# A change to a kernel

A Trainium2 kernel in raw Bass. Each change is traced through the code before it is run; then its result is given, and at the end why.

## The inputs

From the reference program:

~~~python
D_MODEL = 4096
BATCH = 1
SEQ = 256
DEPTH = 1
HGRN_HEADS = 16
HGRN_KEY_DIM = 128
HGRN_VAL_DIM = 128
HGRN_KEY_WIDTH = HGRN_HEADS * HGRN_KEY_DIM
HGRN_VAL_WIDTH = HGRN_HEADS * HGRN_VAL_DIM
CHUNK = 64
CONV_WIDTH = 2048
CONV_GROUPS = 16
CONV_K = 3
SPLIT_SIZES = (
    HGRN_KEY_WIDTH,
    HGRN_KEY_WIDTH,
    HGRN_VAL_WIDTH,
    HGRN_VAL_WIDTH,
    CONV_WIDTH,
    CONV_WIDTH,
    CONV_WIDTH,
    CONV_WIDTH,
    D_MODEL,
    D_MODEL,
)
IN_COLS = sum(SPLIT_SIZES)
EPS = 1e-6
kernel_name = "hgrn2_shortconv_gated_hybrid"
_drawn_inputs = setup_inputs
def setup_inputs(seed: int = 0) -> dict:
    key = jax.random.key(seed)
    ks = jax.random.split(key, 12)
    f32 = jnp.float32
    x = jax.random.normal(ks[0], (BATCH, SEQ, D_MODEL), f32)
    norm_w = 1.0 + 0.02 * jax.random.normal(ks[1], (DEPTH, D_MODEL), f32)
    w_in = jax.random.normal(ks[2], (DEPTH, D_MODEL, IN_COLS), f32) * D_MODEL ** -0.5
    lb_logits = 0.5 * jax.random.normal(ks[3], (DEPTH + 1, HGRN_KEY_WIDTH), f32)
    hgrn_norm_w = 1.0 + 0.02 * jax.random.normal(ks[4], (DEPTH, HGRN_VAL_DIM), f32)
    conv_w = jax.random.normal(ks[5], (DEPTH, CONV_K, CONV_WIDTH), f32) * CONV_K ** -0.5
    w_branch_a = jax.random.normal(ks[6], (DEPTH, HGRN_VAL_WIDTH, D_MODEL), f32) * HGRN_VAL_WIDTH ** -0.5
    w_branch_b = jax.random.normal(ks[7], (DEPTH, CONV_WIDTH, D_MODEL), f32) * CONV_WIDTH ** -0.5
    gate_bias = 0.01 * jax.random.normal(ks[8], (DEPTH, 2, D_MODEL), f32)
    w_out = jax.random.normal(ks[9], (DEPTH, D_MODEL, D_MODEL), f32) * D_MODEL ** -0.5
    final_norm_w = 1.0 + 0.02 * jax.random.normal(ks[10], (D_MODEL,), f32)
    return {"x": x, "norm_w": norm_w, "w_in": w_in, "lb_logits": lb_logits,
            "hgrn_norm_w": hgrn_norm_w, "conv_w": conv_w, "w_branch_a": w_branch_a,
            "w_branch_b": w_branch_b, "gate_bias": gate_bias, "w_out": w_out,
            "final_norm_w": final_norm_w}
def setup_inputs(seed=0):
    import zlib
    import numpy as np
    out = dict(_drawn_inputs(seed))
    spreads = {}
    factors = {'norm_w': 3.142, 'hgrn_norm_w': 64.0, 'gate_bias': 25.331, 'final_norm_w': 8.137}
    for name, (base, spread) in spreads.items():
        noise = np.random.default_rng([zlib.crc32(name.encode()), seed]).standard_normal(out[name].shape)
        drawn = base * np.exp(spread * noise) if base else spread * noise
        out[name] = __import__('jax').numpy.asarray(drawn.astype(out[name].dtype))
    for name, factor in factors.items():
        out[name] = (out[name] * factor).astype(out[name].dtype)
    return out
~~~

## The kernel

This version passes the check below. Parts that the changes do not touch are left out, as marked.

~~~python
import concourse.bass as bass
from concourse import mybir
from contextlib import ExitStack
F32 = mybir.dt.float32
F32R = mybir.dt.float32r
U32 = mybir.dt.uint32
ALU = mybir.AluOpType
ACT = mybir.ActivationFunctionType
AX = mybir.AxisListType
P = 128
T = 256
D = 4096
KT = D // P
BW = 2048
KB = BW // P
GW = 256
OW = 512
KC = 2
RING = 4
CD, CB = KT // KC, KB // KC
NP = BW // GW
NM = D // OW
# ... lines 23 to 30 left out
BLOCK_QF, BLOCK_VG, BLOCK_CH, BLOCK_BG = slice(0, 2), slice(2, 4), slice(5, 7), slice(4, 8, 3)
# ... lines 32 to 34 left out
BRANCH = 2 * CD
MERGE = 2 * CD + 2 * CB
CONV_CHUNK = NP * BRANCH
MERGE_CHUNK = 2 * CONV_CHUNK
OUT_CHUNK = MERGE_CHUNK + NM * MERGE
CONV_GROUP = 2 * NP
MERGE_GROUP = 2 * CONV_GROUP
OUT_GROUP = MERGE_GROUP + 4 * NM
KH = KT // 2
N_SEVEN = 7
O_SEVEN = 6
M_BYTES = 33 * 1024
QRING = 11
# ... lines 48 to 51 left out
        self.units = []
        for kind in kinds:
# ... lines 54 to 56 left out
        self.first = [sum(sizes[:u]) for u in range(len(sizes))]
        self.blocks = sum(sizes)
        self.sevens = sevens
        self.last_seven = kinds.rindex("S")
    def last_block(self, slots):
        return max(m for m in range(self.blocks) if m % QRING in slots)
GATES = Plan("NNSNSNSNSNSNSNSN")
OUTPUT = Plan("NNNSNSNSNSNSNSNN")
TURNS = (0, 4, 1, 5, 2, 6, 3, 7)
# ... lines 66 to 71 stand in the diff
XR_COUNT = (96, 48, 192, 144, 240)
AHEAD_UNITS = 2
NORM_TILES = 4
NORM_AT = {4 + 3 * n: n for n in range(8)}
def build(nc, x, norm_w, w_in, lb_logits, hgrn_norm_w, conv_w, w_branch_a, w_branch_b,
          gate_bias, w_out, final_norm_w, out):
    ctx = ExitStack()
    with ctx:
        def sb(name, shape, dt=F32):
            return ctx.enter_context(nc.sbuf_tensor(name, shape, dt))
        def at(name, shape, offset, dt=F32):
            return nc.alloc_sbuf_tensor_at(name, shape, dt, offset=offset)
        def sem(name):
            return ctx.enter_context(nc.semaphore(name))
        base = (nc.sbuf_base + PERIOD - 1) // PERIOD * PERIOD
        region_u = base
        region_y = region_u + KT * 2 * T * 4
# ... lines 89 to 91 left out
        region_g = region_m + M_BYTES
        region_t = region_g + 2 * 2 * OW * 4
        region_end = region_t + 2 * (T + 2) * 4
        ctx.enter_context(nc.sbuf_tensor("arena", [P, (region_end - nc.sbuf_base + 3) // 4], F32))
# ... lines 96 to 105 left out
        QF = at("QF", [P, QRING, 2 * OW], region_w)
        RP = [at(f"RP{i}", [P, 4, OW], region_r + 2 * i * KC * OW * 4) for i in range(2)]
        WS = [QS[:, KC * i:KC * i + KC, :] for i in range(RING)]
        RAW = [RP[i // 2][:, i % 2 * KC:(i % 2 + 1) * KC, :] for i in range(RING)]
# ... lines 110 to 123 left out
        W2 = 2 * T
# ... lines 125 to 130 left out
        QR = at("QR", [P, 2, T], scr + 16 * T)
        AD = at("AD", [P, 4, P], scr + 24 * T)
        AO = at("AO", [P, 2, P], scr + 32 * T)
# ... lines 134 to 140 stand in the diff
        IDN = sb("IDN", [P, P])
        NW = sb("NW", [P, KT])
# ... lines 143 to 152 left out
        PS = [ctx.enter_context(nc.psum_tensor(f"PS{i}", [P, 2, OW], F32)) for i in range(2)]
        QL = ctx.enter_context(nc.psum_tensor("QL", [P, 4, 512], F32))
# ... lines 155 to 159 left out
        raw_loaded = [sem(f"raw_loaded{i}") for i in range(RING)]
        hi_ready = sem("hi_ready")
        lo_ready = sem("lo_ready")
        w_used = sem("w_used")
        drained = sem("drained")
# ... lines 165 to 187 left out
        v_ready = sem("v_ready")
        t_sum = sem("t_sum")
        t_hi = sem("t_hi")
        t_ready = sem("t_ready")
        block_used = sem("block_used")
        conv_read = sem("conv_read")
# ... lines 194 to 199 stand in the diff
        h_done = sem("h_done")
        fq_turned = sem("fq_turned")
# ... lines 202 to 204 left out
        conv_turned = sem("conv_turned")
# ... lines 206 to 212 left out
        y_ready = sem("y_ready")
# ... lines 214 to 231 left out
            return ST[:, 12 + b:13 + b]
        def pair(t):
# ... lines 234 to 239 stand in the diff
            return [(first, head, 0)] + ([(0, count - head, head)] if count > head else [])
        block = ctx.enter_context(nc.Block())
        @block.sync
        def _(sp):
            sp.dma_start(VEC0[:, :], norm_w.rearrange("a (k p) -> (a k) p", p=P)).then_inc(gain_loaded, 16)
# ... lines 245 to 249 left out
            def load_pair(blocks, i, c, chunk, free=True):
                s = c % RING
                src = w_in[0][rows(c), 0:8 * BW].rearrange("(k p) (g c) -> p k g c", p=P, c=BW)
                src = src[:, :, blocks, bass.ds((i + 1) * GW - GW, GW)]
                if free:
                    sp.wait_ge(lo_ready, chunk - (RING - 1))
                dst = RAW[s][:, :, :].rearrange("p k (g c) -> p k g c", g=2)
                for k in range(KC):
                    sp.dma_start(dst[:, k, :, :], src[:, k, :, :]).then_inc(raw_loaded[s], 16)
            def load_wide(w, col, c, chunk):
                s = c % RING
                sp.wait_ge(lo_ready, chunk - (RING - 1))
                src = w[rows(c), bass.ds(col, OW)]
# ... lines 263 to 267 left out
            def branch(i, kinds, chunk0, first=False):
                for n, blocks in enumerate(kinds):
                    for c in range(CD):
                        if first and n == 0:
                            if c in X_WITH:
                                load_x(X_WITH[c])
                            if c == CD - 1:
                                load_vectors()
                        load_pair(blocks, i, c, chunk0 + BRANCH * i + n * CD + c,
                                  free=not (first and n == 0 and c < RING))
# ... lines 278 to 285 stand in the diff
                sp.wait_ge(lo_ready, chunk - (RING - 1))
                sp.dma_start(RAW[s][:, :, :], src[:, :, bass.ds((i + 1) * OW - OW, OW)]).then_inc(raw_loaded[s], 16 * KC)
# ... lines 288 to 293 stand in the diff
                        sp.wait_ge(merged, i)
                        sp.dma_start(M_DRAM[bass.ds(i + 1 - 2, 1)].rearrange("o p b c -> p (o b) c"), GA[:, :, :]).then_inc(spilled, 16)
                    if u == 9:
                        if first:
                            sp.wait_ge(y_ready, 2 * NP)
# ... lines 299 to 318 left out
            def load_output(k, col, c, chunk):
                s = c % RING
                sp.wait_ge(lo_ready, chunk - (RING - 1))
                src = w_out[0][k * P:(k + 1) * P, col:col + 2 * OW].rearrange("p (g c) -> p g c", c=OW)
# ... lines 323 to 354 left out
        def _(pool):
# ... lines 356 to 364 left out
            for n, m in enumerate(LEVELS[:6]):
                v = MASK[:, n * 64:(n + 1) * 64].rearrange("p (j r) -> p j r", r=m)
                pool.affine_select(out=v, in_=v, compare_op=ALU.is_ge, fill=0.0, base=0,
                                   pattern=[[-2 * m, 64 // m], [0, m]], channel_multiplier=1).then_inc(consts, 1)
# ... lines 369 to 374 stand in the diff
            act.activation(ST[:, 19:20], EPT[:, :], ACT.Sqrt)
            def hi(chunk, s, free=True):
                act.wait_ge(raw_loaded[s], (chunk - s) * (16 * KC // RING) + 16 * KC)
                if free:
                    act.wait_ge(w_used, chunk - (RING - 1))
                act.activation(WS[s][:, :, 0:OW], RAW[s][:, :, :], ACT.Copy).then_inc(hi_ready, 1)
# ... lines 381 to 404 left out
            def gates(i):
                for h in range(2):
                    one = bass.ds(i * 2 + h, 1)
                    act.activation(PRE[:, h * T:(h + 1) * T], SF[:, h * T:(h + 1) * T], ACT.Identity,
                                   scale=OMLB[:, one], bias=LB[:, one])
                act.drain()
                act.activation(K[:, :], PRE[:, :], ACT.Copy, scale=-1.0, bias=1.0).then_inc(gate_f, 1)
# ... lines 412 to 419 left out
            def branch(i, chunk0, a=None, first=False, is_conv=False, norm=False, scaled=False, last=False):
                for slot in range(SLOTS):
# ... lines 422 to 453 left out
                    if is_conv and slot == 15:
                        act.wait_ge(w_used, chunk0 + BRANCH * i + 2 * CD)
                        act.wait_ge(drained, CONV_GROUP + 2 * i + 1)
# ... lines 457 to 459 left out
            branch(0, 0, first=True)
            with act.Fori(1, NP) as i:
# ... lines 462 to 474 stand in the diff
                    act.wait_ge(raw_loaded[t], (chunk - s) * (16 * KC // RING) + 16 * KC)
                block_free(used, n + 2)
                for q, count, done in runs(n, 3):
                    op = act.activation(QS[:, q:q + count, 0:OW], RP[s // 2][:, 1 + done:1 + done + count, :], ACT.Copy)
                op.then_inc(hi_ready, 2)
                for m in range(2):
                    act.wait_ge(t_sum, sums + (2 * n_th + m + 1))
# ... lines 482 to 487 stand in the diff
                act.wait_ge(raw_loaded[s], (chunk - s) * (16 * KC // RING) + 16 * KC)
                block_free(used, n + 1)
# ... lines 490 to 502 stand in the diff
                            plain(plan, chunk0, used, u, h)
            def next_hi(plan, chunk0, used, c):
                n = plan.last_block((2 * c, 2 * c + 1))
                if n < plan.blocks - 1:
                    act.wait_ge(block_used, used + (n + 1))
# ... lines 508 to 521 stand in the diff
                        act.wait_ge(drained, group + 2)
                        act.activation(GA[:, :, :], GA[:, :, :], ACT.Sigmoid).then_inc(merge_gate, 1)
                        act.activation(GB[:, :, :], GB[:, :, :], ACT.Sigmoid).then_inc(merge_gate, 1)
# ... lines 525 to 528 left out
            def turned_hi(n):
                act.wait_ge(m_turned, n + 1)
                if n in (0, 2):
                    first, count = HALF_PAIRS[n // 2]
# ... lines 533 to 538 left out
            def output_hi(half):
                first, count = HALF_PAIRS[half]
# ... lines 541 to 553 left out
                                       accum_out=SSQ[:, b, n + g:n + g + 1]).then_inc(h_sq, 1)
            n_s = 0
# ... lines 556 to 563 stand in the diff
                        turned_hi(NM - 1)
                    n_th = 0
                    for u, (unit, _) in enumerate(OUTPUT.units):
# ... lines 567 to 581 left out
                    held = (p, n, (GA, GB))
                    n_s += 1
                else:
# ... lines 585 to 589 left out
                    held = (p, n, (GA,))
# ... lines 591 to 601 left out
        def _(dve):
            def after():
                dve.drain()
# ... lines 605 to 617 left out
            def lo(chunk, s):
                dve.wait_ge(hi_ready, chunk + 1)
                dve.tensor_tensor(WS[s][:, :, OW:2 * OW], RAW[s][:, :, :], WS[s][:, :, 0:OW],
                                  ALU.subtract).then_inc(lo_ready, 1)
# ... lines 622 to 780 left out
            def attention(a, slot):
# ... lines 782 to 803 left out
                if slot == 14:
                    dve.wait_ge(o_turned, a + 1)
                    ys = Y[:, bass.ds(a * 2, 2), :]
                    dve.tensor_scalar(O[:, :], SS[:, :], HW0, None, ALU.mult)
                    after()
# ... lines 809 to 824 stand in the diff
                            acc = CK[:, t, :]
                            if j == 0:
                                dve.tensor_scalar(acc, UP[:, t, j:T + j], tap, None, ALU.mult)
                            else:
                                dve.scalar_tensor_tensor(acc, UP[:, t, j:T + j], tap, acc, ALU.mult, ALU.add)
# ... lines 830 to 836 stand in the diff
                    dve.tensor_tensor(ys[:, :, T:2 * T], CK[:, :, :], ys[:, :, 0:T], ALU.subtract).then_inc(y_ready, 1)
                    after()
# ... lines 839 to 842 left out
            def branch(i, chunk0, a=None, first=False, is_conv=False, conv_of=None, norm=False, unscaled=False, last=False):
                for slot in range(SLOTS):
# ... lines 845 to 860 left out
                    if first and slot == 10:
                        lower_bounds()
# ... lines 863 to 869 stand in the diff
                    if conv_of is not None and 2 <= slot < 5:
                        convolve(conv_of, slot - 2, SC[1], SC[0])
                    if slot == 7:
                        after()
                        dve.wait_ge(w_used, chunk0 + BRANCH * i + CD)
# ... lines 875 to 895 left out
                    if slot == 15:
# ... lines 897 to 907 left out
                        else:
                            scaled(VG, PS[1]).then_inc(drained, 1)
                        after()
            branch(0, 0, first=True)
            with dve.Fori(1, NP) as i:
# ... lines 913 to 938 stand in the diff
                                           QS[:, q:q + count, 0:OW], ALU.subtract)
                op.then_inc(lo_ready, 2)
                for m in range(2):
                    dve.wait_ge(t_hi, sums_at + (2 * n_th + m + 1))
# ... lines 943 to 946 left out
            def plain(plan, chunk0, u, h):
                c = 2 * u + h
                chunk, n, s = chunk0 + c, plan.first[u] + 2 * h, c % RING
                dve.wait_ge(hi_ready, chunk + 1)
                for q, count, done in runs(n, 2):
# ... lines 952 to 963 stand in the diff
                dve.tensor_tensor(TMP[:, :], c, GB[:, 0, :], ALU.add)
                after()
                dve.tensor_tensor(GB[:, 1, :], d, TMP[:, :], ALU.add).then_inc(drained, 1)
# ... lines 967 to 981 left out
            def merge(i, first=False, last=False):
                chunk = MERGE_CHUNK + MERGE * i
                n_th = 0
                for u, (kind, _) in enumerate(GATES.units):
# ... lines 986 to 998 stand in the diff
                    if c == 2:
                        gates_late(i)
# ... lines 1001 to 1027 left out
            def finish_scale(p, n, tiles):
                after()
                for g, tile in enumerate(tiles):
                    cols = slice((n + g) * OW, (n + g + 1) * OW)
                    fw = FW[p % 2][:, g * OW:(g + 1) * OW].unsqueeze(1).broadcast_to([P, 2, OW])
                    op = dve.tensor_tensor(H[:, :, cols], tile[:, :, :], fw, ALU.mult)
                op.then_inc(h_done, 1)
# ... lines 1035 to 1041 stand in the diff
                dve.tensor_tensor(GA[:, 0, :], e, TMP[:, :], ALU.subtract)
                after()
# ... lines 1044 to 1050 stand in the diff
                after()
            n_s = 0
            n_sq = 0
# ... lines 1054 to 1061 stand in the diff
                            continue
                        if unit == "S":
# ... lines 1064 to 1081 left out
                    held = (p, n, (GA, GB))
                    n_s += 1
                    n_sq += 4
                else:
# ... lines 1086 to 1098 left out
                    held = (p, n, (GA,))
# ... lines 1100 to 1124 left out
        def _(pe):
# ... lines 1126 to 1193 left out
            def turn_conv(a, factor, u):
                pe.wait_ge(drained, CONV_GROUP + 2 * a + 2)
                blocks = [(h, b) for h in range(2) for b in range(2)]
                for g, (h, b) in enumerate(blocks):
                    pe.transpose(factor[:, g * P:(g + 1) * P], CF[:, b, h * P:(h + 1) * P], IDN[:, :])
                turn(u, [CSG[:, b, h * P:(h + 1) * P] for h, b in blocks], conv_turned)
# ... lines 1200 to 1223 left out
            def branch(i, chunk0, group0, a=None, first=False, is_conv=False, conv_of=None, norm=False):
                def between(c):
                    if a is not None:
                        attention(a, c)
                    if first and c == CD + 1:
                        turn_vectors()
                    if not is_conv and c == FQ_AT:
                        turn_fq(i, first)
                    if conv_of is not None and c == CONV_AT:
                        turn_conv(conv_of, SC[1], SC[0])
                    if norm and c == CONV_AT:
                        pe.wait_ge(rms_ready, 1)
                        pe.matmul(OB[:, 0:T], ONES[:, :], DG[:, :], start=True, stop=True).then_inc(rms_spread, 1)
                for n in range(2):
                    group(chunk0 + BRANCH * i, n * CD, CD, U, 0, n, group0 + 2 * i + n, between,
                          free=not first, x_first=first and n == 0, normed=norm and n == 1)
            branch(0, 0, 0, first=True)
            with pe.Fori(1, NP) as i:
# ... lines 1242 to 1249 stand in the diff
                pe.matmul(bank, top, w[:, OW:2 * OW], start=False, stop=False)
                return pe.matmul(bank, low, w[:, 0:OW], start=False, stop=stop)
            def halves_of(k, b):
# ... lines 1253 to 1259 stand in the diff
                for m in range(4):
# ... lines 1261 to 1268 stand in the diff
                    if final and m == 1:
                        op.then_inc(front_done, 1)
                    elif final and m == 3:
                        op.then_inc(w_used, 2 * CD)
                    elif final and m == 2:
                        op.then_inc(block_used, 3)
                    elif first and m == 2:
                        op.then_inc(block_used, 3)
                    elif not by_columns or m == 3:
                        op.then_inc(block_used, 1)
            def seven(plan, chunk0, sums, u, j, n_th, s1):
                chunk, n = chunk0 + 2 * u, plan.first[u]
                start, stop = n_th == 0, n_th == plan.sevens - 1
                pe.wait_ge(lo_ready, chunk + 2)
                three(PS[0][:, 0, :], *halves_of(j, 0), n, start, stop).then_inc(block_used, 1)
                three(QL[:, 0, :], *summed(2, j), n + 1, False, False).then_inc(block_used, 1)
                three(QL[:, 2, :], *halves_of(KH + j, 0), n + 2, False, False).then_inc(block_used, 1)
                pe.wait_ge(t_ready, sums + (2 * n_th + 1))
                three(PS[1][:, 1, :], *s1, n + 3, start, stop).then_inc(block_used, 1)
                three(PS[1][:, 0, :], *summed(1, j), n + 4, start, stop).then_inc(block_used, 1)
# ... lines 1289 to 1311 stand in the diff
                        n = TURN_AT[c - 2 * CD]
                        if n < NM - 1:
                            if n == 0:
                                pe.wait_ge(drained, MERGE_GROUP + 4 * i + 2)
                            if n in (2, 4):
                                pe.wait_ge(m_ready, n)
                                pe.wait_ge(v_sums, 1 + n // 2)
                            if n == NM - 2:
                                pe.wait_ge(drained, OUT_GROUP - 1)
                            pe.wait_ge(m_back[n % 3], n // 3 * 16 + 16)
                            turn_merged(n, MB[n % 3], turn_banks(n))
                gates(i, first)
                chunk0, g = MERGE_CHUNK + MERGE * i, MERGE_GROUP + 4 * i
# ... lines 1325 to 1331 left out
            n_s = 0
            for p, (kind, _, at_chunk, group_at) in enumerate(OUT_PARTS[:-1]):
                chunk = OUT_CHUNK + at_chunk
                if n_s == 2:
                    pe.wait_ge(half_drained, n_s)
                else:
                    pe.wait_ge(drained, OUT_GROUP + group_at - 1)
                if kind == "P":
                    for c in range(CD):
# ... lines 1341 to 1347 stand in the diff
                        pe.wait_ge(m_ready, max(NM - 2, TURNS.index(j // 4) + 1, TURNS.index((j + KH) // 4) + 1))
                    if unit == "S":
                        if n_th == 0:
                            pe.wait_ge(v_ready, 3)
                            pe.wait_ge(drained, OUT_GROUP + group_at)
                            if p == 0:
                                pe.wait_ge(m_ready, NM)
# ... lines 1355 to 1361 stand in the diff
                        turn_merged(NM - 1, GA, turn_banks(NM - 1))
                n_s += 1
            chunk0 = OUT_CHUNK + CD * (NM - 1)
            pe.wait_ge(drained, OUT_GROUP + NM - 2)
# ... lines 1366 to 1391 left out
~~~

## The check

Each version is built for the chip and then run in the instruction-level simulator with its race detector on. The run must end, and the outputs must be finite and agree with the reference within bounds. A version can fail by a data race, a semaphore race, a deadlock, NaN or inf, wrong values, a read of memory that it has not written, or a refusal by the build. The simulator fills memory that was never written with NaN and refuses most reads of bytes that still belong to an earlier tile.

## Change 1, to the kernel above

~~~diff
--- before.py
+++ after.py
@@ -66,6 +66,8 @@
 TURN_AT = {3: 0, 5: 1, 8: 2, 10: 3, 13: 4, 14: 5, 15: 6}
 HALF_PAIRS = ((0, 4), (4, 2))
 GATE_BLOCKS = GATES.blocks - 1
+FIRST_SEVEN = 3
+CONVS = NP - FIRST_SEVEN
 OUT_BLOCKS = OUTPUT.blocks - 1
 OUT_PARTS = (("S", 0, 0, 0), ("P", 2, 32, 2), ("S", 3, 48, 3), ("S", 5, 80, 5), ("P", 7, 112, 7))
 X_PLACES = ((11, 15, 19, 23, 27, 31), (6, 11, 16, 21, 26, 31))
@@ -134,7 +136,10 @@
         O = at("O", [P, W2], scr + 36 * T)
         O2 = at("O2", [P, W2], scr + 44 * T)
         GA, GB = [at(n, [P, 2, OW], region_g + i * 2 * OW * 4) for i, n in enumerate(("GA", "GB"))]
-        CF, CSG, CSF, CK = [at(n, [P, 2, T], region_g + 4 * W2 * i) for i, n in enumerate(("CF", "CSG", "CSF", "CK"))]
+        CF, CSF = GA[:, :, 0:T], GA[:, :, T:2 * T]
+        CSG, CK = GB[:, :, 0:T], GB[:, :, T:2 * T]
+        TX = at("TX", [P, 2, OW], region_y + (2 * KB - 2) * 2 * T * 4)
+        SIG = TX[:, 0, :].rearrange("p (b c) -> p b c", b=2)
         UP = at("UP", [P, 2, T + 2], region_t)
         TMP = at("TMP", [P, OW], region_t)
         MASK = sb("MASK", [P, 6 * 64])
@@ -194,6 +199,10 @@
         spilled = sem("spilled")
         m_back = [sem(f"m_back{i}") for i in range(3)]
         a_out = sem("a_out")
+        front_out = sem("front_out")
+        back_out = sem("back_out")
+        front_summed = sem("front_summed")
+        gate_sig = sem("gate_sig")
         front_done = sem("front_done")
         half_drained = sem("half_drained")
         h_ready = sem("h_ready")
@@ -234,6 +243,10 @@
             return t[:, :].rearrange("p (t n) -> p t n", t=2)
         def turn_banks(n):
             return (PS[0][:, 0, :], PS[0][:, 1, :]) if n >= NM - 2 else [QL[:, 2 * (n % 2) + j, :] for j in range(2)]
+        def used_at(product):
+            return GATE_BLOCKS * product
+        def sums_at(product):
+            return 2 * N_SEVEN * product
         def runs(first, count):
             first %= QRING
             head = min(count, QRING - first)
@@ -278,8 +291,31 @@
             branch(0, (BLOCK_QF, BLOCK_VG), 0, first=True)
             with sp.Fori(1, NP) as i:
                 branch(i, (BLOCK_QF, BLOCK_VG), 0)
-            with sp.Fori(0, NP) as i:
+            with sp.Fori(0, FIRST_SEVEN) as i:
                 branch(i, (BLOCK_BG, BLOCK_CH), CONV_CHUNK)
+            def load_conv(i, k, c, chunk, sum_done):
+                s = c % RING
+                src = w_in[0][k * P:(k + 1) * P, 0:8 * BW].rearrange("p (g c) -> p g c", c=BW)
+                for g, blocks in enumerate((BLOCK_BG, BLOCK_CH)):
+                    if g == 0 and sum_done is not None:
+                        sp.wait_ge(t_sum, sum_done)
+                    if g == 1 or sum_done is None:
+                        sp.wait_ge(lo_ready, chunk - (RING - 1))
+                    dst = RAW[s][:, g, :].rearrange("p (a c) -> p a c", a=2)
+                    sp.dma_start(dst, src[:, blocks, bass.ds((i + 1) * GW - GW, GW)]).then_inc(raw_loaded[s], 16)
+            def conv_seven(i, first=False):
+                chunk, sums = CONV_CHUNK + BRANCH * i, sums_at(i - FIRST_SEVEN)
+                n_th = 0
+                for u, (kind, j) in enumerate(GATES.units):
+                    sum_done = sums - 1 if u == 0 and not first else None
+                    if u >= 2 and GATES.units[u - 2][0] == "S":
+                        n_th += 1
+                        sum_done = sums + (2 * n_th - 1)
+                    for h in range(2):
+                        load_conv(i, j + KH * h, 2 * u + h, chunk + 2 * u + h, None if sum_done is None else sum_done + h)
+            conv_seven(FIRST_SEVEN, first=True)
+            with sp.Fori(FIRST_SEVEN + 1, NP) as i:
+                conv_seven(i)
             def load_gates(i, k, c, chunk):
                 s = c % RING
                 src = w_in[0][k * P:(k + 1) * P, G_A:G_A + 2 * D].rearrange("p (g c) -> p g c", c=D)
@@ -288,6 +324,8 @@
             def merge(i, first=False, last=False):
                 chunk = MERGE_CHUNK + MERGE * i
                 for u, (_, j) in enumerate(GATES.units):
+                    if first and u == 0:
+                        sp.wait_ge(t_sum, sums_at(CONVS))
                     for h in range(2):
                         load_gates(i, j + KH * h, 2 * u + h, chunk + 2 * u + h)
                     if u == 5 and not first:
@@ -369,6 +407,30 @@
                 pool.wait_ge(consts, 7 + 2 * n)
                 pool.affine_select(out=v, in_=v, compare_op=ALU.is_ge, fill=0.0, base=m - 1,
                                    pattern=[[2 * m, 64 // m], [0, m]], channel_multiplier=-1).then_inc(consts, 1)
+            def weight_sums(i, u, n_th):
+                chunk, n = CONV_CHUNK + BRANCH * i + 2 * u, GATES.first[u]
+                s = 2 * u % RING
+                w12, w11, w22, w21 = [RP[s // 2][:, q, :] for q in range(4)]
+                sums = [QF[:, (n + 3 + q) % QRING, OW:2 * OW] for q in range(4)]
+                for t in (s, s + 1):
+                    pool.wait_ge(raw_loaded[t], (chunk - s) * (16 * KC // RING) + 16 * KC)
+                for q, (x, y) in enumerate(((w11, w12), (w22, w12), (sums[0], w22), (sums[2], w21))):
+                    pool.wait_ge(block_used, used_at(i - FIRST_SEVEN) + (n + 3 + q - QRING + 1))
+                    op = pool.tensor_tensor(sums[q], x, y, ALU.add)
+                    if q == 1 or q == 3:
+                        op.then_inc(t_sum, 1)
+                    if q in (1, 2):
+                        pool.drain()
+            def conv_seven(i):
+                n_th = 0
+                for u, (kind, _) in enumerate(GATES.units):
+                    if kind == "S":
+                        weight_sums(i, u, n_th)
+                        n_th += 1
+            pool.wait_ge(v_ready, 1)
+            conv_seven(FIRST_SEVEN)
+            with pool.Fori(FIRST_SEVEN + 1, NP) as i:
+                conv_seven(i)
         @block.scalar
         def _(act):
             act.wait_ge(consts, EPS_WRITTEN)
@@ -462,13 +524,11 @@
                 branch(i, 0, a=i - 1)
             branch(0, CONV_CHUNK, a=NP - 1, is_conv=True, scaled=True)
             branch(1, CONV_CHUNK, is_conv=True, norm=True)
-            with act.Fori(2, NP - 1) as i:
-                branch(i, CONV_CHUNK, is_conv=True)
-            branch(NP - 1, CONV_CHUNK, is_conv=True, last=True)
+            branch(2, CONV_CHUNK, is_conv=True, last=True)
             def block_free(used, n):
                 if n >= QRING:
                     act.wait_ge(block_used, used + (n - QRING + 1))
-            def seven(plan, chunk0, used, sums, u, n_th):
+            def seven(plan, chunk0, used, sums, u, n_th, conv_of=None):
                 chunk, n = chunk0 + 2 * u, plan.first[u]
                 s = 2 * u % RING
                 for t in (s, s + 1):
@@ -482,6 +542,10 @@
                     for q, count, _ in runs(n + 3 + 2 * m, 2):
                         op = act.activation(QS[:, q:q + count, 0:OW], QF[:, q:q + count, OW:2 * OW], ACT.Copy)
                     op.then_inc(t_hi, 1)
+                    if conv_of is not None and m == 0:
+                        act.wait_ge(conv_turned, conv_of + 1)
+                        act.activation(CSF[:, :, :], pair(PS[0][:, 0, :]), ACT.Copy)
+                        act.activation(UP[:, :, 2:T + 2], pair(PS[0][:, 1, :]), ACT.Copy).then_inc(conv_read, 1)
             def plain(plan, chunk0, used, u, h):
                 c = 2 * u + h
                 chunk, n, s = chunk0 + c, plan.first[u] + 2 * h, c % RING
@@ -490,13 +554,13 @@
                 for q, count, done in runs(n, 2):
                     op = act.activation(QS[:, q:q + count, 0:OW], RAW[s][:, done:done + count, :], ACT.Copy)
                 op.then_inc(hi_ready, 1)
-            def product_hi(plan, chunk0, used, sums):
+            def product_hi(plan, chunk0, used, sums, conv_of=None):
                 n_th = 0
                 for u, (kind, _) in enumerate(plan.units):
                     if u < AHEAD_UNITS:
                         continue
                     if kind == "S":
-                        seven(plan, chunk0, used, sums, u, n_th)
+                        seven(plan, chunk0, used, sums, u, n_th, conv_of if n_th == 0 else None)
                         n_th += 1
                     else:
                         for h in range(2):
@@ -508,14 +572,33 @@
                     hi(chunk0 + 2 * CD + c, c, free=False)
                 else:
                     hi(chunk0 + 2 * CD + c, c)
+            def conv_seven(i):
+                chunk, used = CONV_CHUNK + BRANCH * i, used_at(i - FIRST_SEVEN)
+                product_hi(GATES, chunk, used, sums_at(i - FIRST_SEVEN), conv_of=i - 1)
+                act.wait_ge(block_used, used + (GATES.first[GATES.last_seven] + 6))
+                act.wait_ge(y_ready, i + NP)
+                act.activation(TX[:, 1, :], PS[0][:, 0, :], ACT.Copy).then_inc(a_out, 1)
+                for c in range(RING):
+                    if c == 2:
+                        act.wait_ge(front_done, i + (1 - FIRST_SEVEN))
+                        act.activation(GA[:, :, :], QL[:, 0:2, :], ACT.Copy).then_inc(front_out, 1)
+                    if c == 3:
+                        act.wait_ge(w_used, chunk + 2 * CD)
+                        act.activation(GB[:, :, :], QL[:, 2:4, :], ACT.Copy).then_inc(back_out, 1)
+                    next_hi(GATES, chunk, used, c)
+                act.wait_ge(front_summed, i + (1 - FIRST_SEVEN))
+                act.activation(SIG, CSF[:, :, :], ACT.Sigmoid).then_inc(gate_sig, 1)
+            act.wait_ge(v_ready, 1)
+            conv_seven(FIRST_SEVEN)
+            with act.Fori(FIRST_SEVEN + 1, NP) as i:
+                conv_seven(i)
             def merge(i, first=False, last=False):
                 chunk = MERGE_CHUNK + MERGE * i
                 group = MERGE_GROUP + 4 * i
-                act.wait_ge(v_ready, 1)
-                product_hi(GATES, chunk, GATE_BLOCKS * i, 2 * N_SEVEN * i)
+                product_hi(GATES, chunk, used_at(i + CONVS), sums_at(i + CONVS), conv_of=NP - 1 if first else None)
                 for c in range(2 * CB + RING):
                     if c < RING:
-                        next_hi(GATES, chunk, GATE_BLOCKS * i, c)
+                        next_hi(GATES, chunk, used_at(i + CONVS), c)
                     else:
                         hi(chunk + 2 * CD + c, c % RING)
                     if c == RING:
@@ -556,8 +639,8 @@
             for p, (kind, n, at_chunk, _) in enumerate(OUT_PARTS):
                 chunk = OUT_CHUNK + at_chunk
                 if kind == "S":
-                    used = GATE_BLOCKS * NM + OUT_BLOCKS * n_s
-                    sums = 2 * N_SEVEN * NM + 2 * O_SEVEN * n_s
+                    used = used_at(NM + CONVS) + OUT_BLOCKS * n_s
+                    sums = sums_at(NM + CONVS) + 2 * O_SEVEN * n_s
                     if p == 0:
                         for h in range(2):
                             plain(OUTPUT, chunk, used, AHEAD_UNITS, h)
@@ -809,16 +892,15 @@
                     dve.tensor_copy(ys[:, :, 0:T], pair(O))
                     after()
                     dve.tensor_tensor(ys[:, :, T:2 * T], pair(O), ys[:, :, 0:T], ALU.subtract).then_inc(y_ready, 1)
-            def convolve(a, step, factor, u, held=False):
+            def convolve(a, step, factor=None, u=None):
                 if step == 0:
                     dve.wait_ge(conv_turned, a + 1)
                     dve.memset(UP[:, :, 0:2], 0.0)
-                    op = dve.tensor_copy(UP[:, :, 2:T + 2], pair(u))
-                    if held:
-                        op = dve.tensor_copy(CSF[:, :, :], pair(factor))
-                    op.then_inc(conv_read, 1)
+                    dve.tensor_copy(UP[:, :, 2:T + 2], pair(u)).then_inc(conv_read, 1)
                     after()
                 if step == 1:
+                    if u is None:
+                        dve.wait_ge(conv_read, a + 1)
                     for j in range(3):
                         for t in range(2):
                             tap = VT2[:, bass.ds(a * 2 + (16 * j + t), 1)]
@@ -830,7 +912,7 @@
                         after()
                 if step == 2:
                     ys = Y[:, bass.ds(a * 2 + KB, 2), :]
-                    dve.tensor_tensor(CK[:, :, :], CK[:, :, :], CSF[:, :, :] if held else pair(factor), ALU.mult)
+                    dve.tensor_tensor(CK[:, :, :], CK[:, :, :], CSF[:, :, :] if factor is None else pair(factor), ALU.mult)
                     after()
                     dve.tensor_copy(ys[:, :, 0:T], CK[:, :, :])
                     after()
@@ -863,7 +945,7 @@
                     if a is not None:
                         attention(a, slot)
                     if last and slot == 10:
-                        dve.wait_ge(w_used, MERGE_CHUNK - CD + (N_SEVEN + 1) // KC)
+                        dve.wait_ge(w_used, CONV_CHUNK + BRANCH * FIRST_SEVEN - CD + (N_SEVEN + 1) // KC)
                         seven_sums(N_SEVEN, XT)
                     if last and slot == 12:
                         seven_lo(0, N_SEVEN, XT, U[:, 0:N_SEVEN, P:T], U[:, 0:N_SEVEN, T + P:2 * T])
@@ -913,26 +995,25 @@
                 branch(i, 0, a=i - 1)
             branch(0, CONV_CHUNK, a=NP - 1, is_conv=True)
             branch(1, CONV_CHUNK, is_conv=True, conv_of=0, norm=True)
-            with dve.Fori(2, NP - 1) as i:
-                branch(i, CONV_CHUNK, is_conv=True, conv_of=i - 1, unscaled=True)
-            branch(NP - 1, CONV_CHUNK, is_conv=True, conv_of=NP - 2, unscaled=True, last=True)
-            def seven(plan, chunk0, used, sums_at, u, n_th):
+            branch(2, CONV_CHUNK, is_conv=True, conv_of=1, unscaled=True, last=True)
+            def seven(plan, chunk0, used, sums_at, u, n_th, given=False):
                 chunk, n = chunk0 + 2 * u, plan.first[u]
                 s = 2 * u % RING
-                w12, w11, w22, w21 = [RP[s // 2][:, q, :] for q in range(4)]
-                sums = [QF[:, (n + 3 + q) % QRING, OW:2 * OW] for q in range(4)]
-                for t in (s, s + 1):
-                    dve.wait_ge(raw_loaded[t], (chunk - s) * (16 * KC // RING) + 16 * KC)
-                if n + 6 >= QRING:
-                    dve.wait_ge(block_used, used + (n + 6 - QRING + 1))
-                for q, count, done in runs(n + 3, 2):
-                    op = dve.tensor_tensor(QF[:, q:q + count, OW:2 * OW], RP[s // 2][:, 1 + done:1 + done + count, :],
-                                           w12.unsqueeze(1).broadcast_to([P, count, OW]), ALU.add)
-                op.then_inc(t_sum, 1)
-                after()
-                dve.tensor_tensor(sums[2], sums[0], w22, ALU.add)
-                after()
-                dve.tensor_tensor(sums[3], sums[2], w21, ALU.add).then_inc(t_sum, 1)
+                if not given:
+                    w12, w11, w22, w21 = [RP[s // 2][:, q, :] for q in range(4)]
+                    sums = [QF[:, (n + 3 + q) % QRING, OW:2 * OW] for q in range(4)]
+                    for t in (s, s + 1):
+                        dve.wait_ge(raw_loaded[t], (chunk - s) * (16 * KC // RING) + 16 * KC)
+                    if n + 6 >= QRING:
+                        dve.wait_ge(block_used, used + (n + 6 - QRING + 1))
+                    for q, count, done in runs(n + 3, 2):
+                        op = dve.tensor_tensor(QF[:, q:q + count, OW:2 * OW], RP[s // 2][:, 1 + done:1 + done + count, :],
+                                               w12.unsqueeze(1).broadcast_to([P, count, OW]), ALU.add)
+                    op.then_inc(t_sum, 1)
+                    after()
+                    dve.tensor_tensor(sums[2], sums[0], w22, ALU.add)
+                    after()
+                    dve.tensor_tensor(sums[3], sums[2], w21, ALU.add).then_inc(t_sum, 1)
                 dve.wait_ge(hi_ready, chunk + 2)
                 for q, count, done in runs(n, 3):
                     op = dve.tensor_tensor(QS[:, q:q + count, OW:2 * OW], RP[s // 2][:, 1 + done:1 + done + count, :],
@@ -952,12 +1033,54 @@
                     op = dve.tensor_tensor(QS[:, q:q + count, OW:2 * OW], RAW[s][:, done:done + count, :],
                                            QS[:, q:q + count, 0:OW], ALU.subtract)
                 op.then_inc(lo_ready, 1)
+            def conv_seven(i):
+                chunk, used, sums = CONV_CHUNK + BRANCH * i, used_at(i - FIRST_SEVEN), sums_at(i - FIRST_SEVEN)
+                n_th = 0
+                for u, (kind, _) in enumerate(GATES.units):
+                    if u < AHEAD_UNITS:
+                        continue
+                    if kind == "S":
+                        seven(GATES, chunk, used, sums, u, n_th, given=True)
+                        n_th += 1
+                    else:
+                        for h in range(2):
+                            plain(GATES, chunk, u, h)
+                    if u in (3, 5):
+                        convolve(i - 1, (u - 1) // 2)
+                a, c, d, e = PS[0][:, 0, :], PS[0][:, 1, :], PS[1][:, 0, :], PS[1][:, 1, :]
+                dve.wait_ge(a_out, i + (1 - FIRST_SEVEN))
+                dve.tensor_tensor(TX[:, 0, :], c, TX[:, 1, :], ALU.add)
+                after()
+                dve.tensor_tensor(TX[:, 1, :], d, TX[:, 0, :], ALU.add)
+                for n in range(2):
+                    lo(chunk + 2 * CD + n, n)
+                dve.wait_ge(front_out, i + (1 - FIRST_SEVEN))
+                dve.tensor_tensor(GA[:, :, :], GA[:, :, :], TX[:, :, :], ALU.subtract)
+                after()
+                for b in range(2):
+                    op = dve.tensor_tensor(GA[:, b, :], e, GA[:, b, :], ALU.add)
+                op.then_inc(front_summed, 1)
+                lo(chunk + 2 * CD + 2, 2)
+                dve.wait_ge(back_out, i + (1 - FIRST_SEVEN))
+                dve.tensor_tensor(GB[:, 0, :], a, GB[:, 0, :], ALU.add)
+                dve.tensor_tensor(GB[:, 1, :], GB[:, 1, :], TX[:, 1, :], ALU.add).then_inc(drained, 1)
+                after()
+                lo(chunk + 2 * CD + 3, 3)
+                dve.tensor_tensor(CSG[:, :, :], CSG[:, :, :], CK[:, :, :], ALU.mult)
+                dve.tensor_tensor(CF[:, :, :], CF[:, :, :], CSF[:, :, :], ALU.mult)
+                after()
+                dve.wait_ge(gate_sig, i + (1 - FIRST_SEVEN))
+                dve.tensor_tensor(CF[:, :, :], CF[:, :, :], SIG, ALU.mult).then_inc(drained, 1)
+                after()
+            conv_seven(FIRST_SEVEN)
+            with dve.Fori(FIRST_SEVEN + 1, NP) as i:
+                conv_seven(i)
             def gates_early(i):
                 a, c, d, e = PS[0][:, 0, :], PS[0][:, 1, :], PS[1][:, 0, :], PS[1][:, 1, :]
                 dve.wait_ge(bias_loaded, 32 * i + 32)
                 dve.tensor_tensor(GA[:, 0, :], GA[:, 0, :], GB[:, 0, :], ALU.add)
                 after()
-                dve.wait_ge(block_used, GATE_BLOCKS * i + (GATES.first[GATES.last_seven] + 6))
+                dve.wait_ge(block_used, used_at(i + CONVS) + (GATES.first[GATES.last_seven] + 6))
                 dve.tensor_tensor(GB[:, 0, :], a, GB[:, 0, :], ALU.add)
                 dve.tensor_tensor(GA[:, 0, :], e, GA[:, 0, :], ALU.add)
                 after()
@@ -986,13 +1109,13 @@
                     if u < AHEAD_UNITS:
                         continue
                     if kind == "S":
-                        seven(GATES, chunk, GATE_BLOCKS * i, 2 * N_SEVEN * i, u, n_th)
+                        seven(GATES, chunk, used_at(i + CONVS), sums_at(i + CONVS), u, n_th)
                         n_th += 1
                     else:
                         for h in range(2):
                             plain(GATES, chunk, u, h)
-                    if first and 2 <= u < 5:
-                        convolve(NP - 1, u - 2, PS[0][:, 0, :], PS[0][:, 1, :], held=True)
+                    if first and u in (3, 5):
+                        convolve(NP - 1, (u - 1) // 2)
                 for c in range(2 * CB + RING):
                     if c == 0:
                         gates_early(i)
@@ -1035,7 +1158,7 @@
                 after()
             def output_early(p, n_s):
                 c, d, e = PS[0][:, 1, :], PS[1][:, 0, :], PS[1][:, 1, :]
-                dve.wait_ge(a_out, n_s + 1)
+                dve.wait_ge(a_out, CONVS + n_s + 1)
                 dve.tensor_tensor(TMP[:, :], c, GB[:, 0, :], ALU.add)
                 after()
                 dve.tensor_tensor(GB[:, 1, :], d, TMP[:, :], ALU.add)
@@ -1044,7 +1167,7 @@
                 dve.tensor_tensor(GA[:, 1, :], e, GB[:, 1, :], ALU.subtract).then_inc(drained, 1)
                 after()
             def output_late(chunk, n_s):
-                dve.wait_ge(front_done, NM + n_s + 1)
+                dve.wait_ge(front_done, CONVS + NM + n_s + 1)
                 dve.tensor_tensor(GA[:, :, :], QL[:, 0:2, :], GA[:, :, :], ALU.add).then_inc(half_drained, 1)
                 dve.wait_ge(w_used, chunk + 2 * CD)
                 dve.tensor_tensor(GB[:, :, :], QL[:, 2:4, :], GB[:, :, :], ALU.add).then_inc(drained, 1)
@@ -1054,8 +1177,8 @@
             for p, (kind, n, at_chunk, _) in enumerate(OUT_PARTS):
                 chunk = OUT_CHUNK + at_chunk
                 if kind == "S":
-                    used = GATE_BLOCKS * NM + OUT_BLOCKS * n_s
-                    sums = 2 * N_SEVEN * NM + 2 * O_SEVEN * n_s
+                    used = used_at(NM + CONVS) + OUT_BLOCKS * n_s
+                    sums = sums_at(NM + CONVS) + 2 * O_SEVEN * n_s
                     n_th = 0
                     for u, (unit, _) in enumerate(OUTPUT.units):
                         if u < AHEAD_UNITS:
@@ -1242,8 +1365,7 @@
                 branch(i, 0, 0, a=i - 1)
             branch(0, CONV_CHUNK, CONV_GROUP, a=NP - 1, is_conv=True)
             branch(1, CONV_CHUNK, CONV_GROUP, is_conv=True, conv_of=0, norm=True)
-            with pe.Fori(2, NP) as i:
-                branch(i, CONV_CHUNK, CONV_GROUP, is_conv=True, conv_of=i - 1)
+            branch(2, CONV_CHUNK, CONV_GROUP, is_conv=True, conv_of=1)
             def three(bank, top, low, q, start, stop):
                 w = QS[:, q % QRING, :]
                 pe.matmul(bank, top, w[:, 0:OW], start=start, stop=False)
@@ -1253,7 +1375,7 @@
                 return U[:, k, b * P:(b + 1) * P], U[:, k, T + b * P:T + (b + 1) * P]
             def summed(n, j):
                 return SV[:, n, j, 0:P], SV[:, n, j, P:2 * P]
-            def plain(plan, chunk0, u, j, back_drained=None):
+            def plain(plan, chunk0, u, j, front=None, back=None, between=None):
                 chunk, n = chunk0 + 2 * u, plan.first[u]
                 first, final = u == 0, u == len(plan.units) - 1
                 by_columns = first or final
@@ -1261,8 +1383,12 @@
                     g, h = (m // 2, m % 2) if by_columns else (m % 2, m // 2)
                     if m in (0, 1 if by_columns else 2):
                         pe.wait_ge(lo_ready, chunk + h + 1)
-                    if first and m == 2 and back_drained is not None:
-                        pe.wait_ge(drained, back_drained)
+                    if m == 0 and front is not None:
+                        pe.wait_ge(*front)
+                    if m == 2 and back is not None:
+                        pe.wait_ge(*back)
+                    if m == 2 and between is not None:
+                        between()
                     for b in range(2):
                         op = three(QL[:, 2 * g + b, :], *halves_of(j + KH * h, b), n + 2 * h + g,
                                    first and h == 0, final and h == 1)
@@ -1289,23 +1415,35 @@
                 pe.wait_ge(t_ready, sums + (2 * n_th + 2))
                 three(PS[0][:, 1, :], *summed(0, j), n + 5, start, stop).then_inc(block_used, 1)
                 three(QL[:, 3, :], *halves_of(KH + j, 1), n + 6, False, False).then_inc(block_used, 1)
-            def gates(i, first):
-                pe.wait_ge(v_ready, 1)
-                pe.wait_ge(y_ready, 2 * NP - 1)
-                pe.wait_ge(drained, MERGE_GROUP + 4 * i - 2)
+            def product_of(chunk0, sums, front, back, conv_of, sevens_ready):
                 n_th = 0
                 for u, (kind, j) in enumerate(GATES.units):
                     if kind == "S":
                         if n_th == 0:
-                            pe.wait_ge(drained, MERGE_GROUP + 4 * i)
-                            if first:
-                                pe.wait_ge(conv_read, NP)
-                        seven(GATES, MERGE_CHUNK + MERGE * i, 2 * N_SEVEN * i, u, j, n_th, halves_of(j, 1))
+                            pe.wait_ge(*sevens_ready)
+                        seven(GATES, chunk0, sums, u, j, n_th, halves_of(j, 1))
                         n_th += 1
+                    elif u == 0:
+                        plain(GATES, chunk0, u, j, front, back)
+                    elif u == 1 and conv_of is not None:
+                        plain(GATES, chunk0, u, j, between=lambda: turn_conv(conv_of, PS[0][:, 0, :], PS[0][:, 1, :]))
                     else:
-                        plain(GATES, MERGE_CHUNK + MERGE * i, u, j)
-                    if first and u == 0:
-                        turn_conv(NP - 1, PS[0][:, 0, :], PS[0][:, 1, :])
+                        plain(GATES, chunk0, u, j)
+            def conv_seven(i, first=False):
+                n = i - FIRST_SEVEN
+                front, back = ((y_ready, NP + FIRST_SEVEN - 1), None) if first else ((front_out, n), (back_out, n))
+                product_of(CONV_CHUNK + BRANCH * i, sums_at(n), front, back, i - 1, (conv_read, i))
+            pe.wait_ge(v_ready, 1)
+            conv_seven(FIRST_SEVEN, first=True)
+            with pe.Fori(FIRST_SEVEN + 1, NP) as i:
+                conv_seven(i)
+            def gates(i, first):
+                chunk0, sums = MERGE_CHUNK + MERGE * i, sums_at(i + CONVS)
+                if first:
+                    product_of(chunk0, sums, (front_out, CONVS), (back_out, CONVS), NP - 1, (conv_read, NP))
+                else:
+                    pe.wait_ge(drained, MERGE_GROUP + 4 * i - 2)
+                    product_of(chunk0, sums, None, None, None, (drained, MERGE_GROUP + 4 * i))
             def merge(i, first=False, last=False):
                 def between(c):
                     if last and c - 2 * CD in TURN_AT:
@@ -1341,7 +1479,7 @@
                         pe.wait_ge(lo_ready, chunk + c + 1)
                         product(0, c % RING, U, c * KC, KT).then_inc(w_used, 1)
                     continue
-                sums = 2 * N_SEVEN * NM + 2 * O_SEVEN * n_s
+                sums = sums_at(NM + CONVS) + 2 * O_SEVEN * n_s
                 n_th = 0
                 for u, (unit, j) in enumerate(OUTPUT.units):
                     if p == 0:
@@ -1355,7 +1493,7 @@
                         seven(OUTPUT, chunk, sums, u, j, n_th, (OX[:, j, 0:P], OX[:, j, P:2 * P]))
                         n_th += 1
                     else:
-                        plain(OUTPUT, chunk, u, j, OUT_GROUP + group_at if n_s == 2 else None)
+                        plain(OUTPUT, chunk, u, j, back=(drained, OUT_GROUP + group_at) if n_s == 2 and u == 0 else None)
                     if p == 0 and u == 0:
                         pe.wait_ge(merged, NM)
                         pe.wait_ge(m_ready, NM - 1)
~~~

### Trace

1. Hunks in order.
- Constants: FIRST_SEVEN = 3, CONVS = 5.
- Buffers: CF/CSF become column halves of GA, and CSG/CK of GB. TX and SIG lie over the last two rows of Y.
- Semaphores: front_out, back_out, front_summed and gate_sig are new. used_at and sums_at are bases.
- SP: branches 3..7 load through load_conv. Merge 0 waits on t_sum.
- Pool: weight_sums writes QF and increments t_sum.
- ACT: conv_seven, plus copies of PS[0] into CSF and UP.
- DVE: convolve loses `held`, seven gains `given`, conv_seven is new, and the a_out and front_done counts move.
- PE: branch 2 is the last old branch. product_of serves both conv and gates.

2. Block counts. GATES has 9 N and 7 S, so 9·4 + 7·7 = 85 blocks, taking N as 4 and S as 7, as PE `seven` and `plain` issue them. The first plain increments block_used 3+1 and the final one 3, so a product gives 84 = GATE_BLOCKS. `used_at(p)` = 84p and `sums_at(p)` = 14p. Merge 0 starts at product 5, t_sum 70. These agree on all engines.

3. Can Pool overwrite a live QF slot? For u=2, n=8: sums go to blocks 11..14, slots 0..3. The waits are `used + (n + 3 + q - QRING + 1)` = used+1..used+4. PE's first unit gives 3 at m=2, after blocks 0, 2 and 1, then 4. At u=4, n=19, blocks 22..25 wait for 12..15. Each wait covers the slot's former block. Operands are SBUF only, legal for GpSimd, and each core reads only its own partitions; drains follow q=1 and q=2. Sums match the old ones: w11+w12, w22+w12, then +w22, then +w21.

4. Does SP overwrite RAW while Pool still reads it? The old lo_ready covered the sums; it no longer does. Slot s holds w12, w11, last read at q=1 (first t_sum); slot s+1 holds w22, w21, finished at q=3 (second). The wait is `sum_done + h`. For u=4, n_th=1: sums+1, sums+2. For u=0 of a later trip it is sums-1, sums, the previous unit 14. For h=1, g=0 the wait names only t_sum, yet w22 is also read by ACT and DVE. SP has already passed h=0, g=1, which waits lo_ready ≥ chunk-3, and `op.then_inc(lo_ready, 2)` moves that count two at a time, so unit u-2 is done. Merge 0 waits t_sum ≥ 70.

5. t_sum now has two producers, Pool then DVE. DVE's first merge increment comes after its conv_seven(7), whose t_hi waits follow ACT's t_sum waits up to 70. So the increments are ordered.

6. PE start. conv_seven(3) waits y_ready ≥ 10 (8 attention + 2 conv). Unit 1 at m=2 runs turn_conv(2), which waits drained ≥ CONV_GROUP+6, then writes PS[0]. ACT reads both PS[0] banks after `conv_turned ≥ conv_of + 1` and increments conv_read; the sevens wait conv_read ≥ 3. On later trips QL waits front_out and back_out ≥ n, copied at the end of trip n. PS[1] readers on DVE precede the second drained increment.

7. Is there a cycle? ACT at u=2 waits conv_turned between its two t_hi. PE needs lo_ready of units 0 and 1, made in the preceding lookahead, and drained, front_out and back_out of the previous trip. At the tail, ACT c=2 waits front_done, which PE gives at m=1 of the final unit with no new dependence. For c=3, slots 6 and 7, last block 84: hi waits w_used, given by `op.then_inc(w_used, 2 * CD)`. No cycle shows.

8. UP's zero columns: the memset is no longer run for a ≥ 2. UP shares region_t with TMP. conv_seven uses TX instead of TMP, and gates_early follows convolve(7), so zeros of convolve(1) survive on the printed lines.

9. Arithmetic. Output forms GA0 = QL0+e-(c+a), GA1 = QL1+e-(d+c+a), GB0 = QL2+a, GB1 = QL3+(d+c+a). conv_seven gives the same with TX0 = c+a, TX1 = d+TX0. Columns: g=0 holds blocks 4 and 7, so CF and CSF; g=1 holds 5 and 6, so CSG and CK.

10. DVE's own order in conv_seven, line by line:
`dve.tensor_tensor(TX[:, 0, :], c, TX[:, 1, :], ALU.add)`, `after()`,
`dve.tensor_tensor(TX[:, 1, :], d, TX[:, 0, :], ALU.add)`, then two `lo`, then `dve.wait_ge(front_out, ...)`, then `dve.tensor_tensor(GA[:, :, :], GA[:, :, :], TX[:, :, :], ALU.subtract)`.
The last reads TX[:, 1, :], just written by DVE. No `after()` stands between, and the write increments nothing. Is there another path? The lo calls wait hi_ready for the next chunks, whose ACT work depends on raw_loaded and block_used, not on this write.
So no semaphore or drain orders that read after that write. The Trainium skill's VectorE page says a same-engine read-after-write is not made safe by the pipeline flush. It adds that one intervening op removed the staleness measured, and here two lo ops intervene, so silicon would likely read right; a detector that wants a drain or semaphore would still report it. Every other dependent DVE pair in this function has `after()` between, including GA's two steps, GB to CSG, and CF twice.

11. TX against others: ACT writes SIG after front_summed, when TX[:, 0, :] is no longer read. Y rows 30..31 are written only by convolve(7), in merge 0 at u=5, after SIG was read. ACT's GA and GB copies follow y_ready ≥ i+NP, after CK and CSF were used.

12. front_done now counts conv products too. output_late moved to CONVS+NM+n_s+1. gates_late's lines are left out; whether it waits on front_done cannot be told.

13. Weighing. Slots, counts, loads and arithmetic close. One access stays open on every schedule: the read of TX[:, 1, :] in the GA subtraction, ordered after its write by neither drain nor semaphore. It would be met in the first conv_seven trip. The forecast is a data race; a pass remains possible if the detector accepts the two intervening DVE instructions.

Verdict before the run: it fails with a data race (chance of passing: 42 in 100).

### Result

The version failed with a data race.

~~~text
RaceCondition: Single-core race (core 0)
WRITE(QS_59) without proper synchronization with prior op READ(QF_60) which is Pool instruction #26, but this WRITE is only synchronized with Pool instructions through #25.
Prior Instruction I-2618 :  PL TensorTensor wait:S[block_used]>=3 out=[dt.float32@QF_60_set+2560:[[11264, 128], [1, 512]]] in=[dt.float32@QF_60_set+512:[[11264, 128], [1, 512]], dt.float32@RP0_61_set+1024:[[2048, 128], [1, 512]]] op=AluOpType.add 
Current Instruction I-6176 : DVE TensorTensor wait:S[t_hi]>=1 out=[dt.float32r@QS_59_set+512:[[11264, 128], [1024, 2], [1, 512]]] in=[dt.float32@QF_60_set+512:[[11264, 128], [1024, 2], [1, 512]], dt.float32r@QS_59_set:[[11264, 128], [1024, 2], [1, 512]]] op=AluOpType.subtract  update:S[t_ready]++1
~~~

## Trying a fix

The DVE line, waiting on t_hi>=1, writes the low parts over columns 512 on of slots 0 and 1, in place. The Pool line, instruction #26, is q=2 of `weight_sums`: it reads sums[0] at QF+512 and w22 at RP0+1024, and writes slot 2 at +2560. The change increments t_sum at q=1; ACT answers with t_hi, so DVE may overwrite sums[0] before q=2 has read it. The old DVE order hid this reuse. The first t_sum must follow q=2. Incrementing there keeps two counts per unit and every later wait; SP's reload of w12 and w11 merely waits longer. The second pair is sound, since q=3 carries its own increment. Step 10's undrained read of TX[:, 1, :] is another same-buffer ordering gap, so a drain goes there too.

~~~diff
--- before.py
+++ after.py
@@ -418,5 +418,5 @@
                     pool.wait_ge(block_used, used_at(i - FIRST_SEVEN) + (n + 3 + q - QRING + 1))
                     op = pool.tensor_tensor(sums[q], x, y, ALU.add)
-                    if q == 1 or q == 3:
+                    if q == 2 or q == 3:
                         op.then_inc(t_sum, 1)
                     if q in (1, 2):
@@ -1053,4 +1053,5 @@
                 after()
                 dve.tensor_tensor(TX[:, 1, :], d, TX[:, 0, :], ALU.add)
+                after()
                 for n in range(2):
                     lo(chunk + 2 * CD + n, n)
~~~

With t_sum raised by q=2, t_hi and the in-place subtraction follow both readers of sums[0]. The added wait is block_used at used+n-5, reached through earlier blocks, so no cycle arises; fourteen increments per product remain. The drain closes the TX read. The main risk is a second fault hidden so far, such as a front_done count in the left-out `gates_late` lines that now includes five conv products. Chance of passing: 73 in 100.

The patched version passed the check.

The run confirms that the two edits together pass; it was not run on a chip, and the drain was not tested alone. Moving the increment cures the fault and gives up the overlap of ACT's copy with Pool's third sum. "The first t_sum must follow q=2" is too strong: DVE could instead wait for the second `t_sum` before that subtraction. The forecast's `front_done` risk guessed at left-out lines; the run shows no failure there.

## Why change 1 failed

The rule, from the message and the code: an overwrite by one engine must be ordered after every earlier read of its bytes by another, reads by the engine that produced them included. A signal raised before such a read cannot order it. In the old kernel DVE computed the third sum itself, followed by `after()`, before its in-place subtraction, so the same early increment was harmless. The skill's overview calls unsynchronised access to the same memory a real hazard; a chip could build the third sum from a low part.

The trace in hindsight. Right outcome, wrong cause: step 10's TX read is not the reported pair. Step 3 decided the miss: it asked only "Can Pool overwrite a live QF slot?", not whether DVE overwrites a sum Pool still reads. Step 13 is false: "Slots, counts, loads and arithmetic close" and "One access stays open"; slot 0 was open too.

Step 10's own doubt has its `after()` in the patched version; whether that read alone would be reported was not run. Step 12 rested on left-out lines. The definition of QS was also left out, but the `block_used` waits before QF writes and PE's `w[:, OW:2 * OW]` imply that it shares bytes with QF. The pass shows no deadlock in the patched version, as step 7 held.

To carry over. When work moves away from the engine that later overwrites its results, check that some wait or chain of waits orders each overwrite after the moved work's own last read of those bytes, not merely after their write.
